# A change to a kernel

A Trainium2 kernel in raw Bass. Each change is traced through the code before it is run; then its result is given, and at the end why.

## The inputs

From the reference program:

~~~python
D_MODEL = 1024
BATCH = 1
SEQ = 256
DEPTH = 1
HEAD_DIM = 64
SWA_HEADS = 8
SWA_KV_HEADS = 2
SWA_WINDOW = 128
SWA_BLOCK = 128
RNN_WIDTH = D_MODEL
RNN_BLOCKS = 16
RNN_BLOCK_WIDTH = RNN_WIDTH // RNN_BLOCKS
RNN_CONV = 4
RGLRU_C = 8.0
MOBA_HEADS = 8
MOBA_BLOCK = 256
MOBA_TOPK = 3
NUM_BUCKETS = 32
MAX_DISTANCE = 2048
D_FF = 2816
FFN_CONV = 3
RMS_EPS = 1e-6
NEG_INF = -1e30
N_BRANCH = 3
SWA_Q = SWA_HEADS * HEAD_DIM
SWA_KV = SWA_KV_HEADS * HEAD_DIM
MOBA_W = MOBA_HEADS * HEAD_DIM
IN_WIDTHS = (SWA_Q, SWA_KV, SWA_KV, RNN_WIDTH, RNN_WIDTH, MOBA_W, MOBA_W, MOBA_W, N_BRANCH * D_MODEL)
IN_OFFSETS = tuple(sum(IN_WIDTHS[:i + 1]) for i in range(len(IN_WIDTHS) - 1))
D_IN = sum(IN_WIDTHS)
D_MIX = SWA_Q + RNN_WIDTH + MOBA_W
DEPTH_2 = 2
CHUNK = 64
MEM_LEN = 256
HEAD_GROUP = 64
A_WIDTH = 384
B_WIDTH = 320
C_WIDTH = 320
MIX_WIDTH = A_WIDTH + B_WIDTH + C_WIDTH
N_MIX_GROUPS = MIX_WIDTH // HEAD_GROUP
C_GROUPS = C_WIDTH // HEAD_GROUP
A_KERNEL = 31
X_HEADS = 4
def setup_inputs(seed=0):
    out = dict(first_inputs(seed))
    for name, value in second_inputs(seed + 1).items():
        if name != "x":
            out[name + "_2"] = value
    return out
def setup_inputs(seed=0):
    import zlib
    import numpy as np
    out = dict(_drawn_inputs(seed))
    spreads = {}
    factors = {'norm_mix': 2.819,
     'qnorm_a': 4.773,
     'knorm_a': 8.0,
     'sinks': 5.302,
     'rnn_conv_b': 4.051,
     'rnn_gate_a_b': 8.0,
     'rnn_gate_x_b': 8.0,
     'qnorm_c': 6.119,
     'knorm_c': 8.0,
     'ffn_conv_b': 4.348,
     'ln_a_g_2': 3.002,
     'ln_a_b_2': 3.082,
     'ln_c_g_2': 3.085,
     'ln_c_b_2': 4.079,
     'norm_x_g_2': 7.356,
     'norm_mem_g_2': 4.947,
     'norm_final_g_2': 8.449,
     'norm_ffn_g_2': 3.677}
    for name, (base, spread) in spreads.items():
        noise = np.random.default_rng([zlib.crc32(name.encode()), seed]).standard_normal(out[name].shape)
        drawn = base * np.exp(spread * noise) if base else spread * noise
        out[name] = __import__('jax').numpy.asarray(drawn.astype(out[name].dtype))
    for name, factor in factors.items():
        out[name] = (out[name] * factor).astype(out[name].dtype)
    return out
~~~

## The kernel

This version passes the check below. Parts that the changes do not touch are left out, as marked.

~~~python
from contextlib import ExitStack
import numpy as np
import concourse.bass as bass
from concourse import mybir
ALU = mybir.AluOpType
ACT = mybir.ActivationFunctionType
F32 = mybir.dt.float32
F32R = mybir.dt.float32r
U32 = mybir.dt.uint32
I32 = mybir.dt.int32
AX_X = mybir.AxisListType.X
P = 128
T = 256
TB = T // P
D = 1024
DC = D // P
# ... lines 17 to 23 left out
NE = 8
DE = 3584
JE = DE // 512
TAPS_A = 31
SLOT = 2048
RAW = 6
RING = 4
SPLIT = 3
BAND = 384
BAND_ROWS = 32
LATE_MODS = (20, 22, 23)
SPARE_MODS = {0: RING, 1: RING + 1, 21: RING, 22: RING + 1, 23: RING}
LATE_SPARE = (21, 22)
# ... lines 37 to 42 stand in the diff
       ("rnn_gate_a_b", 8), ("rnn_gate_x_b", 8), ("rnn_lambda", 8),
       ("ffn_conv_w", 132), ("ffn_conv_b", 44),
       ("norm_mix_g_2", 16), ("norm_x_g_2", 16), ("norm_mem_g_2", 16), ("norm_ffn_g_2", 16), ("norm_final_g_2", 8),
       ("conv_a_w_2", 186), ("conv_a_b_2", 6), ("ln_a_g_2", 6), ("ln_a_b_2", 6), ("mix_out_g_2", 16),
# ... lines 47 to 67 left out
NORM = {"mix": 0, "ffn": 1, "mix0": 2, "x0": 3, "ffn0": 4, "mix1": 5, "x1": 6, "ffn1": 7}
# ... lines 69 to 159 left out
def build_program(nc, w, onehot, out, bias_dram):
# ... lines 161 to 177 left out
    landed_at, total, size_of, plain_no, split_no, slot_of = {}, [0] * RAW, {}, {}, {}, []
# ... lines 179 to 201 left out
    n_split = len(split_no)
# ... lines 203 to 209 left out
    def moe_raw(k):
        return RING + k % RAW if k % RAW < RAW - RING else (ring_no + k % RAW - (RAW - RING)) % RING
    ctx = ExitStack()
    with ctx:
# ... lines 214 to 216 left out
        def sem(name):
            if name not in sems:
                sems[name] = ctx.enter_context(nc.semaphore(name))
            return sems[name]
        raw = sb("raw", [P, RAW, SLOT])
        whi = sb("whi", [P, SPLIT, SLOT], F32R)
        wlo = sb("wlo", [P, SPLIT, SLOT], F32R)
# ... lines 224 to 230 left out
        work = sb("work", [P, DC, T])
# ... lines 232 to 239 left out
        ident = sb("ident", [P, P])
# ... lines 241 to 246 left out
        pair = ctx.enter_context(nc.psum_tensor("pair", [P, PAIRS, 2, 512], F32))
        misc = ctx.enter_context(nc.psum_tensor("misc", [P, 4, 512], F32))
        banks = pair[:, :, :, :].rearrange("p a b c -> p (a b) c")
# ... lines 250 to 324 left out
        token_root, token_rs = tiny[:, 4, 0:2], tiny[:, 5, 0:2]
        hn_hi, hn_lo = [b[:, :, :].rearrange("p a b -> p (a b)").rearrange("p (i d) -> p i d", i=TB) for b in (hh, hl)]
# ... lines 327 to 333 left out
        h_hi = [ohf[:, 2 * D + b * 512:2 * D + (b + 1) * 512] for b in range(2)]
        h_lo = [olf[:, 2 * D + b * 512:2 * D + (b + 1) * 512] for b in range(2)]
# ... lines 336 to 355 left out
        def _(sp):
# ... lines 357 to 360 left out
            for _, slots, _ in groups:
                for parts, _ in slots:
                    if plain_no.get(n) in LATE_SPARE:
                        sp.wait_ge(sem("merged_f"), 4)
                    elif freed_by[n] is not None:
                        j = plain_no.get(freed_by[n])
                        if j is None:
                            sp.wait_ge(sem("lo_ready"), split_no[freed_by[n]] + 1)
# ... lines 369 to 373 left out
                    for src, c0, nc_, col, width, at_ in parts:
                        sp.dma_start(dst[:, c0:c0 + nc_, at_:at_ + width],
                                     src.rearrange("(c p) m -> p c m", p=P)[:, :, col:col + width])\
                          .then_inc(sem(f"landed{raw_of(n)}"), 16)
# ... lines 378 to 387 left out
            def load(E, e, k):
                r = moe_raw(k)
                sp.wait_ge(sem("lo_ready"), E * MOE_SLOTS + (n_split + k - RAW + 1))
                src, width = source(e, k % MOE_SLOTS)
                sp.dma_start(raw[:, r, :].rearrange("p (c m) -> p c m", m=width), src).then_inc(sem(f"landed{r}"), 16)
# ... lines 393 to 415 left out
        def _(pool):
# ... lines 417 to 494 left out
            for l in range(2):
# ... lines 496 to 498 left out
                pool.wait_ge(sem("h_lo"), DC * (NORM[f"mix{l}"] + 1))
# ... lines 500 to 515 left out
            pool.wait_ge(sem("h_lo"), DC * (NORM["x1"] + 1))
# ... lines 517 to 527 left out
        def _(act):
            st = {"hi": 0}
            def ahead(i):
                while st["hi"] <= min(i, n_split - 1):
                    i_, n = st["hi"], slot_of[st["hi"]]
                    st["hi"] += 1
                    act.wait_ge(sem(f"landed{raw_of(n)}"), landed_at[n])
                    if i_ >= SPLIT:
                        act.wait_ge(sem("slot_used"), i_ - SPLIT + 1)
                    size = size_of[n]
                    act.copy(whi[:, i_ % SPLIT, 0:size], raw[:, raw_of(n), 0:size]).then_inc(sem("hi_ready"), 1)
            def ahead_of(g, n=2):
                ahead(split_no[first_slot[g]] + n)
            def group(g):
                last = first_slot[g] + len(groups[g][1]) - 1
                ahead(split_no[last] + 2)
                act.wait_ge(sem("slot_used"), split_no[last] + 1)
                return pair[:, pair_seq[g] % PAIRS, :, 0:T]
            def norm(name, src, after, shift=None):
                k = NORM[name]
                for j in range(4):
# ... lines 549 to 551 left out
                    act.activation(work[:, 2 * j:2 * j + 2, :], src[:, 2 * j:2 * j + 2, :], ACT.Square).then_inc(sem("sq_ready"), 1)
# ... lines 553 to 557 left out
            def high(name, shift=None):
                k = NORM[name]
                for c in range(DC):
                    act.wait_ge(sem("h_scaled"), DC * k + c + 1)
                    if shift is None:
                        act.copy(hh[:, c], work[:, c]).then_inc(sem("h_hi"), 1)
                    else:
                        act.activation(hh[:, c], work[:, c], ACT.Identity, bias=mod[:, shift + c:shift + c + 1])\
                            .then_inc(sem("h_hi"), 1)
            act.wait_ge(sem("c_landed"), 16)
            act.activation(cact[:], cact[:], ACT.Silu).then_inc(sem("c_ready"), 1)
            for j in range(4):
                act.wait_ge(sem("x_turned"), j + 1)
                act.copy(xT[:, 2 * j:2 * j + 2, :], banks[:, j, :].rearrange("p (c t) -> p c t", c=2)).then_inc(sem("x_copied"), 1)
                act.wait_ge(sem("x_copied"), j + 1)
                act.activation(start_sq[:, 2 * j:2 * j + 2, :], xT[:, 2 * j:2 * j + 2, :], ACT.Square).then_inc(sem("sq_ready"), 1)
            def row_copy(i):
                act.wait_ge(sem("mod_direct"), i + 1)
                act.copy(mod_row(i)[1], mod_row(i)[0]).then_inc(sem("mod_row"), 1)
# ... lines 577 to 591 left out
            def split_group(g):
                ahead_of(g)
                act.wait_ge(sem("slot_used"), split_no[first_slot[g]] + 1)
# ... lines 595 to 602 left out
            for j, g in enumerate(stage_groups["xr"]):
                ps = split_group(g)
                act.copy(xrp[:, 2 * j:2 * j + 2, 3:3 + T], ps).then_inc(sem("act_read"), 1)
            for j, g in enumerate(stage_groups["yr"]):
                ps = split_group(g)
                act.copy(yg[:, 2 * j:2 * j + 2, :], ps).then_inc(sem("act_read"), 1)
# ... lines 609 to 629 left out
            def hidden_out(half):
                act.wait_ge(sem("rnn_ob"), half + 1)
                act.copy(oph[:, 4 + 4 * half:8 + 4 * half, :], work[:, 4 * half:4 * half + 4, :]).then_inc(sem("rnn_ob_hi"), 1)
# ... lines 633 to 635 left out
            for stage, dst in tiles:
                for j, g in enumerate(stage_groups[stage]):
# ... lines 638 to 645 left out
                    act.copy(dst[:, 2 * j:2 * j + 2, :], ps).then_inc(sem("act_read"), 1)
# ... lines 647 to 651 left out
            for j, g in enumerate(stage_groups["va"]):
                ps = split_group(g)
                act.copy(va, ps[:, :, 0:P]).then_inc(sem("act_read"), 1)
# ... lines 655 to 657 left out
            def values_out(j):
                ps = split_group(stage_groups["vc"][j])
                act.copy(vc[:, :, j * 256:(j + 1) * 256], ps).then_inc(sem("act_read"), 1)
# ... lines 661 to 669 left out
            def turned(h):
# ... lines 671 to 673 left out
                act.copy(pt_buf[h % 2], misc[:, 2, 0:384]).then_inc(sem("att_pt_sb"), 1)
            def out_high(i):
                act.wait_ge(sem("att_o"), 2 * i + 2)
                chunk = i if i < 4 else 8 + i
                act.copy(oph[:, chunk], att_bank(i)).then_inc(sem("att_out_hi"), 1)
# ... lines 679 to 697 left out
            for j in range(4):
                ahead_of(stage_groups["branch_c"][j])
                act.wait_ge(sem("merged_f"), j + 1)
                act.activation(oph[:, 16 + 2 * j:18 + 2 * j, :], mrg[:, j % 2], ACT.Copy, scale=0.5).then_inc(sem("merged_hi"), 1)
# ... lines 702 to 706 left out
            for j in range(FC + 2):
# ... lines 708 to 718 left out
                if j >= 2:
                    act.wait_ge(sem("u_ready"), j - 1)
                    act.copy(oph[:, j - 2], uf[:, (j - 2) % 3]).then_inc(sem("u_hi"), 1)
            for l in range(2):
# ... lines 723 to 735 left out
                act.copy(y8[:, 3:5, :], ps).then_inc(sem("act_read"), 1)
                ps = group(stage_groups[f"mix_bgcg{l}"][0])
                act.copy(y8[0:64, 5, :], ps[0:64, 0]).then_inc(sem("mix_bg2"), 1)
                act.copy(cg[:, 2, :], ps[:, 1]).then_inc(sem("act_read"), 1)
                ps = group(stage_groups[f"mix_cg{l}"][0])
                act.copy(cg[:, 0:2, :], ps).then_inc(sem("act_read"), 1)
# ... lines 742 to 754 left out
                def keys(j):
                    ps = group(stage_groups[f"xk{l}"][j])
                    act.copy(keys_at[0][:, 2 * j:2 * j + 2, :], ps).then_inc(sem("kvq_hi"), 1)
                def values(j):
                    ps = group(stage_groups[f"xv{l}"][j])
                    act.copy(values_at[0][:, :, j * 256:(j + 1) * 256], ps).then_inc(sem("kvq_hi"), 1)
# ... lines 761 to 766 left out
                for i in range(TB):
                    act.wait_ge(sem("v_turned"), 2 * l + i + 1)
                    act.copy(vtok[:, i, :], misc[:, 2 + i, 0:384]).then_inc(sem("spatial_ready"), 1)
                keys(2)
                act.wait_ge(sem("ws_turned"), l + 1)
                act.copy(wst[:, 0:4, :], misc[:, 0, :].rearrange("p (g j) -> p g j", g=4)).then_inc(sem("spatial_ready"), 1)
                act.copy(wst[:, 4, :], misc[:, 1, 0:P]).then_inc(sem("spatial_ready"), 1)
# ... lines 774 to 785 left out
                act.activation(work[:], y8, ACT.Square).then_inc(sem("mix_sq"), 1)
# ... lines 787 to 791 left out
                for c in range(DC):
                    act.wait_ge(sem("y_scaled"), DC * l + c + 1)
                    act.copy(hh[:, c], work[:, c]).then_inc(sem("y_hi"), 1)
                values(3)
                norm(f"x{l}", xT, f"mixout{l}")
                for j, g in enumerate(stage_groups[f"xq{l}"]):
                    ps = group(g)
                    act.copy(queries[0][:, 2 * j:2 * j + 2, :], ps).then_inc(sem("kvq_hi"), 1)
# ... lines 800 to 808 left out
                def x_out(h):
                    act.wait_ge(sem("x_o"), 4 * l + h + 1)
                    act.copy(hh[:, 2 * h:2 * h + 2, :], x_bank(l, h).rearrange("p (a b) -> p a b", a=2)).then_inc(sem("xo_hi"), 1)
                xexp(0)
                for h in range(4):
# ... lines 814 to 817 left out
                    act.copy(queries[0][:, 2 * h:2 * h + 2, :], misc[:, 2 + h % 2, :].rearrange("p (a b) -> p a b", a=2))\
# ... lines 819 to 822 left out
                if l == 0:
                    norm("ffn0", xT, "xo0")
                    ups2 = stage_groups["up2"]
                    for j in range(FC + 1):
                        if j < FC:
                            ps = group(ups2[j])
                            if j >= 3:
                                act.wait_ge(sem("dve_read"), reads_at[ups2[j - 3]])
                            act.activation(sg[:, j % 3], ps[:, 0], ACT.Silu).then_inc(sem("up2_silu"), 1)
# ... lines 832 to 837 stand in the diff
                for c in (2 * j, 2 * j + 1):
# ... lines 839 to 861 stand in the diff
                    act.copy(xg2_hi[:, 2 * b:2 * b + 2], banks[:, b, :].rearrange("p (c u s) -> p c u s", c=2, u=2)).then_inc(sem("m_xhi"), 1)
            def moe_expert(i, u, p):
                E = 2 * i + (u + NE * p)
                st["k"] = 2
                def upto(k):
                    while st["k"] <= k:
                        moe_hi(E, st["k"])
                        st["k"] += 1
                def hidden_hi(j):
                    act.wait_ge(sem("m_hT"), E * JE + (j + 1))
                    act.copy(h_hi[j % 2], misc[:, 0, :]).then_inc(sem("m_hhi"), 1)
                for j in range(JE):
                    upto(gate_last(j) + 2)
                    act.wait_ge(sem("slot_used"), E * MOE_SLOTS + (n_split + gate_last(j) + 1))
# ... lines 876 to 878 left out
                    if j == 4:
                        act.wait_ge(sem("m_ct"), E + 1)
                        act.copy(comb_t[u], misc[:, 1, 0:T]).then_inc(sem("m_c"), 1)
                        act.wait_ge(sem("m_yl"), E + 1)
                        act.copy(weigh_slot[:], misc[:, 1, T:T + 1]).then_inc(sem("m_w"), 1)
                upto(MOE_SLOTS - 2)
                hidden_hi(JE - 1)
                upto(MOE_SLOTS)
                if u == 1:
                    gathered_hi(i + (1 + (NE // 2 + 1) * p))
                upto(MOE_SLOTS + 1)
                act.wait_ge(sem("slot_used"), E * MOE_SLOTS + (n_split + MOE_SLOTS))
                act.wait_ge(sem("m_w"), E + 1)
                act.activation(ye_hi, misc[:, 2:4, :].rearrange("p a b -> p (a b)"), ACT.Copy, scale=weigh_slot[:])\
                    .then_inc(sem("m_yc"), 1)
            def moe_pass(p):
                gathered_hi((NE // 2 + 1) * p)
# ... lines 896 to 903 stand in the diff
            with act.If(over > 0):
                moe_pass(1)
            act.wait_ge(sem("moe_added"), 1)
            act.activation(work[:, 0:4, :].rearrange("p a b -> p (a b)"), x_acc[:, 0], ACT.Square, accum_out=tiny[:, 6, 0:1])\
# ... lines 908 to 911 left out
        def _(pe):
            def three(out_, w_hi, w_lo, x_hi, x_lo, start, stop, weights_move=False):
                for i, (a, b) in enumerate(((w_hi, x_hi), (w_hi, x_lo), (w_lo, x_hi))):
# ... lines 915 to 922 left out
            def dense_group(g, xh, xl, weights_move=False, width=256, chunk0=0, each_chunk=None):
# ... lines 924 to 927 left out
                for k, (_, nch) in enumerate(slots):
                    n = first_slot[g] + k
                    i = split_no[n]
                    pe.wait_ge(sem("lo_ready"), i + 1)
# ... lines 932 to 934 left out
                    for m, c in halves:
# ... lines 936 to 938 left out
                        wh, wl = whi[:, i % SPLIT, c * 256:(c + 1) * 256], wlo[:, i % SPLIT, c * 256:(c + 1) * 256]
                        start, stop = done + c == 0, k == len(slots) - 1 and c == nch - 1
                        if weights_move:
                            tok = slice(m * P, (m + 1) * P)
                            ins = three(pair[:, q, m, 0:width], wh[:, 0:width], wl[:, 0:width], xh[:, x, tok],
                                        xl[:, x, tok], start, stop, True)
# ... lines 945 to 947 left out
                    ins.then_inc(sem("slot_used"), 1)
# ... lines 949 to 955 left out
            def mod_product(j):
# ... lines 957 to 959 left out
                pe.wait_ge(sem(f"landed{raw_of(n)}"), landed_at[n])
# ... lines 961 to 983 left out
            def h_chunk(k):
                return lambda c: (sem("h_lo"), DC * k + c + 1)
# ... lines 986 to 1001 left out
            pe.transpose(misc[:, 1, 0:P], stage_rows[:, 0, :], ident[:]).then_inc(sem("pe_start"), 1)
# ... lines 1003 to 1012 left out
            for v in range(1, NV):
                pe.transpose(misc[:, 0, (v - 1) * P:v * P], stage_rows[:, v, :], ident[:]).then_inc(sem("pe_start"), 1)
# ... lines 1015 to 1133 left out
            for l in range(2):
                k0 = NORM[f"mix{l}"]
                first = True
                for stage in ("mixa", "mix_bg", "mix_bgcg", "mix_cg", "mix_bin", "mix_binuv", "mix_u", "mix_v"):
                    for g in stage_groups[f"{stage}{l}"]:
                        dense_group(g, hh, hl, each_chunk=h_chunk(k0) if first else None)
                        first = False
# ... lines 1141 to 1223 left out
                for h in range(4):
# ... lines 1225 to 1228 left out
                    for mc in range(2):
                        for i in range(TB):
                            at = mc * T + i * P
                            ins = pe.transpose(misc[:, 2 + h % 2, at:at + P], xp[:, b, i, mc * P:(mc + 1) * P], ident[:])
# ... lines 1233 to 1244 left out
                if l == 0:
                    into_norm("xo0", "ffn0", hh, hl, each_chunk=lambda c: (sem("xo_lo"), c // 2 + 1))
                    for i, g in enumerate(stage_groups["up2"]):
                        dense_group(g, hh, hl, each_chunk=h_chunk(NORM["ffn0"]) if i == 0 else None)
                    into_norm("down2", "mix1", oph, opl, each_chunk=lambda c: (sem("u2_lo"), c + 1))
            def routed(j):
                pe.wait_ge(sem("h_scaled"), DC * NORM["ffn1"] + 2 * j + 2)
                for c in (2 * j, 2 * j + 1):
                    for i in range(TB):
                        ins = pe.matmul(misc[:, 2 + i, 0:NE], work[:, c, i * P:(i + 1) * P], rw[:, c, :],
# ... lines 1255 to 1257 left out
                pe.wait_ge(sem("sq_ready"), 4 * NORM["ffn1"] + j + 1)
# ... lines 1259 to 1264 left out
            pe.wait_ge(sem("router_landed"), 16)
            for j, g in enumerate(stage_groups["xo1"]):
                dense_group(g, hh, hl, each_chunk=(lambda c: (sem("xo_lo"), 4 + c // 2 + 1)) if j == 0 else None)
# ... lines 1268 to 1278 stand in the diff
                    if c % 4 == 3:
                        ins.then_inc(sem("x_turned"), 1)
            pe.wait_ge(sem("top_gap"), 1)
# ... lines 1282 to 1285 left out
            pe.matmul(misc[:, 0, 0:NE], tri, sel[:, 0], start=True, stop=True)
            pe.matmul(misc[:, 0, NE:2 * NE], tri, sel[:, 1], start=True, stop=False)
            pe.matmul(misc[:, 0, NE:2 * NE], ones[:], sel[:, 0], start=False, stop=True)
            pe.matmul(misc[:, 0, 16:16 + NE], ones[:], sel[:, 0], start=True, stop=False)
# ... lines 1290 to 1299 stand in the diff
                            for i in range(TB):
                                ins = pe.matmul(banks[:, b, c * T:(c + 1) * T], part[:, i, f:f + P],
                                                place[:, i].rearrange("p u s -> p (u s)"), start=(k == 0 and i == 0), stop=(k == 1 and i == 1))
                    ins.then_inc(sem("m_x"), 1)
            def scatter(r, dst, cb, E):
                pe.wait_ge(sem("m_yc"), E)
                pe.wait_ge(sem("m_yl"), E)
                pe.wait_ge(sem("m_c"), E)
                tok, cols = slice((r // 2) * P, (r // 2 + 1) * P), slice((r % 2) * 512, (r % 2 + 1) * 512)
                pe.matmul(dst, comb_t[cb][:, tok], ye_hi[:, cols], start=True, stop=False)
                pe.matmul(dst, comb_t[cb][:, tok], ye_lo[:, cols], start=False, stop=True).then_inc(sem("m_s"), 1)
            def moe_expert(i, u, p):
                E, S, G = 2 * i + (u + NE * p), 2 * i + (u + (NE + 1) * p), i + (NE // 2 + 1) * p
                def gate_or_up(j, kind):
                    for half in range(2):
                        k = (0 if j == 0 else 6 * j - 2) + 2 * kind + half
                        q = (n_split + k) % SPLIT
                        if j == 0 and kind == 0:
                            pe.wait_ge(sem("m_xlo"), G * 4 + (2 * half + 2))
                        pe.wait_ge(sem("lo_ready"), E * MOE_SLOTS + (n_split + k + 1))
                        for c in range(4):
                            x = slice((4 * half + c) * P, (4 * half + c + 1) * P)
                            col = slice(c * 512, (c + 1) * 512)
                            ins = three(pair[:, j % 2, kind, :], whi[:, q, col], wlo[:, q, col], xg_hi[u][:, x], xg_lo[u][:, x],
                                        half == 0 and c == 0, half == 1 and c == 3, True)
                        ins.then_inc(sem("slot_used"), 1)
                def turn(j):
                    pe.wait_ge(sem("m_mul"), E * JE + (j + 3))
                    for c in range(4):
                        ins = pe.transpose(misc[:, 0, c * P:(c + 1) * P], sh[:, j % 2, c * P:(c + 1) * P], ident[:])
                    ins.then_inc(sem("m_hT"), 1)
                def down(j, halves=(0, 1)):
                    pe.wait_ge(sem("m_hlo"), E * JE + (j + 1))
                    if j == 0:
                        pe.wait_ge(sem("x_copied"), 4 + 4)
                        pe.wait_ge(sem("m_yc"), E + 1)
                        pe.wait_ge(sem("m_yl"), E + 1)
                    for half in halves:
                        k = (6 * j + 8 if j < JE - 1 else 6 * j + 4) + half
                        q = (n_split + k) % SPLIT
                        pe.wait_ge(sem("lo_ready"), E * MOE_SLOTS + (n_split + k + 1))
                        for c in range(2):
                            x = slice((2 * half + c) * P, (2 * half + c + 1) * P)
                            for m in range(2):
                                col = slice(c * D + m * 512, c * D + (m + 1) * 512)
                                ins = three(misc[:, 2 + m, :], whi[:, q, col], wlo[:, q, col], h_hi[j % 2][:, x], h_lo[j % 2][:, x],
                                            j == 0 and half == 0 and c == 0, j == JE - 1 and half == 1 and c == 1, True)
                        ins.then_inc(sem("slot_used"), 1)
                for j in range(JE):
                    pe.wait_ge(sem("m_mul"), E * JE + (max(j, 1) + 1))
# ... lines 1350 to 1352 left out
                    if j in SCATTER_AT:
                        r = SCATTER_AT.index(j)
                        pe.wait_ge(sem("m_added"), S * 4 + (r + 4))
                        if r == 2:
                            pe.wait_ge(sem("m_c"), E + 2)
                            pe.wait_ge(sem("m_w"), E + 1)
                        scatter(r, misc[:, 1, :], 1 - u, E + 1)
                    gate_or_up(j, 1)
                    if j == JE - 1:
# ... lines 1362 to 1366 left out
                    if j == 3:
                        pe.wait_ge(sem("m_gw"), E + 1)
                        pe.wait_ge(sem("m_added"), S * 4 + 6)
                        for i_ in range(TB):
                            pe.transpose(misc[:, 1, i_ * P:(i_ + 1) * P], place[:, i_, u, :].bitcast(F32), ident[:])
                        for i_ in range(TB):
                            ins = pe.matmul(misc[:, 1, T:T + 1], place[:, i_, u, :].bitcast(F32), weigh[:, i_:i_ + 1],
                                            start=(i_ == 0), stop=(i_ == TB - 1))
                        ins.then_inc(sem("m_ct"), 1)
                if u == 1:
# ... lines 1377 to 1383 stand in the diff
                pe.wait_ge(sem("m_xlo"), 4 * (NE // 2 + 1) * (p + 1))
                for r in range(4):
                    scatter(r, banks[:, r, :], 1, NE * (p + 1) + 1)
# ... lines 1387 to 1389 left out
            with pe.If(over > 0):
                pe.wait_ge(sem("m_added"), 4 * (NE + 1) + 4)
                moe_pass(1)
        @block.vector
        def _(dve):
# ... lines 1395 to 1399 left out
            def ahead(i):
                while st["lo"] <= min(i, n_split - 1):
                    i_, n = st["lo"], slot_of[st["lo"]]
                    st["lo"] += 1
                    dve.wait_ge(sem("hi_ready"), i_ + 1)
                    size = size_of[n]
                    dve.tensor_tensor(wlo[:, i_ % SPLIT, 0:size], raw[:, raw_of(n), 0:size],
                                      whi[:, i_ % SPLIT, 0:size].bitcast(F32), ALU.subtract).then_inc(sem("lo_ready"), 1)
            def ahead_of(g, n=2):
                ahead(split_no[first_slot[g]] + n)
            def group(g):
                last = first_slot[g] + len(groups[g][1]) - 1
                ahead(split_no[last] + 2)
                dve.wait_ge(sem("slot_used"), split_no[last] + 1)
# ... lines 1414 to 1416 left out
            def low(dst, src, hi, name):
                dve.tensor_tensor(dst, src, hi.bitcast(F32), ALU.subtract).then_inc(sem(name), 1)
            def norm(name, src, gains, shift=None):
                k = NORM[name]
# ... lines 1421 to 1426 left out
                def lowered(c):
                    dve.wait_ge(sem("h_hi"), DC * k + c + 1)
                    if shift is None:
                        low(hl[:, c], work[:, c], hh[:, c], "h_lo")
                    else:
                        dve.scalar_tensor_tensor(hl[:, c], work[:, c], mod[:, shift + c:shift + c + 1],
                                                 hh[:, c].bitcast(F32), ALU.add, ALU.subtract).then_inc(sem("h_lo"), 1)
# ... lines 1434 to 1439 left out
            def mod_slot(j):
                n = mod_slots[j]
                dve.wait_ge(sem(f"landed{raw_of(n)}"), landed_at[n])
# ... lines 1443 to 1512 left out
            def gated(t):
                dve.wait_ge(sem("rnn_i"), t + 1)
                dve.tensor_tensor(work[:, t], work[:, t], xc[:, t % 2], ALU.mult).then_inc(sem("rnn_ix"), 1)
# ... lines 1516 to 1541 left out
            def rnn_scan(half):
# ... lines 1543 to 1552 left out
                dve.tensor_tensor(work[:, q, :], wm, yg[:, q, :], ALU.mult).then_inc(sem("rnn_ob"), 1)
# ... lines 1554 to 1602 left out
            def gated_branch(j, k):
                g = stage_groups[("branch_a", "branch_b", "branch_c")[k]][j]
                dve.wait_ge(sem("slot_used"), split_no[first_slot[g]] + 1)
# ... lines 1606 to 1644 left out
            for j, g in enumerate(stage_groups["branch_c"]):
# ... lines 1646 to 1653 left out
                dve.scalar_tensor_tensor(opl[:, 16 + 2 * j:18 + 2 * j, :], mrg[:, j % 2], 0.5,
                                         oph[:, 16 + 2 * j:18 + 2 * j, :].bitcast(F32), ALU.mult, ALU.subtract).then_inc(sem("merged_lo"), 1)
            for j, g in enumerate(stage_groups["w_out"]):
# ... lines 1657 to 1686 left out
                    low(opl[:, j - 2], uf[:, (j - 2) % 3], oph[:, j - 2], "u_lo")
                if j == 2:
                    modulation(20, 24)
# ... lines 1690 to 1695 stand in the diff
            for l in range(2):
                norm(f"mix{l}", xT, lambda c: col("norm_mix_g_2", DC * l + c))
                dve.wait_ge(sem("mix_padded"), l + 1)
                for t, g in enumerate(stage_groups[f"mixa{l}"]):
# ... lines 1700 to 1725 left out
                for c in range(DC):
                    dve.wait_ge(sem("mem_hi"), DC * l + c // 2 * 2 + 2)
                    dve.scalar_tensor_tensor(opl[:, c], misc[:, c // 2, (c % 2) * T:(c % 2 + 1) * T], vec[:, mg + c:mg + c + 1],
                                             oph[:, c].bitcast(F32), ALU.mult, ALU.subtract).then_inc(sem("mem_lo"), 1)
# ... lines 1730 to 1798 left out
                for c in range(DC):
                    dve.wait_ge(sem("y_spread"), 4 * l + c // 2 + 1)
                    dve.scalar_tensor_tensor(work[:, c], y8[:, c], col("mix_out_g_2", DC * l + c),
                                             misc[:, c // 2, (c % 2) * T:(c % 2 + 1) * T], ALU.mult, ALU.mult).then_inc(sem("y_scaled"), 1)
                for c in range(DC):
                    dve.wait_ge(sem("y_hi"), DC * l + c + 1)
                    low(hl[:, c], work[:, c], hh[:, c], "y_lo")
                memory_low("xv", 3)
                for j, g in enumerate(stage_groups[f"mixout{l}"]):
                    add_plain(g, j)
                norm(f"x{l}", xT, lambda c: col("norm_x_g_2", DC * l + c))
                for j, g in enumerate(stage_groups[f"xq{l}"]):
# ... lines 1811 to 1833 left out
                    low(queries[1][:, 2 * h:2 * h + 2, :], misc[:, 2 + h % 2, :].rearrange("p (a b) -> p a b", a=2),
                        queries[0][:, 2 * h:2 * h + 2, :], "x_pt_lo")
                    if h >= 1:
                        x_out_low(h - 1)
# ... lines 1838 to 1843 stand in the diff
                    for j in range(FC + 1):
                        if j < FC:
                            ps = group(ups2[j])
                            dve.wait_ge(sem("up2_silu"), j + 1)
# ... lines 1848 to 1853 left out
                    for j, g in enumerate(stage_groups["down2"]):
                        add_plain(g, j)
            ahead(n_split - 1)
            dve.wait_ge(sem("moe_consts"), 3)
            dve.wait_ge(sem("logits_done"), 1)
            link(dve.tensor_copy(logit[:], misc[:, 2:4, 0:NE]))
# ... lines 1860 to 1862 left out
            link(dve.tensor_tensor(topw[:, :, 0], best[:, :, 1], best[:, :, 0], ALU.subtract))
            dve.wait_ge(sem("root_ready"), ROOTS.index("ffn1") + 1)
            link(dve.reciprocal(token_rs, token_root))
            dve.tensor_tensor(topw[:, :, 0], topw[:, :, 0], token_rs, ALU.mult).then_inc(sem("top_gap"), 1)
            link(dve.tensor_copy(topw[:, :, 2:4], besti[:, :, 0:2]))
            for i in range(TB):
                for k in range(2):
                    ins = dve.tensor_scalar(pick[:, k, i], iota[:, 0:NE], topw[:, i, 2 + k:3 + k], None, ALU.is_equal)
# ... lines 1871 to 1873 left out
            link(dve.reciprocal(topw[:, :, 3], topw[:, :, 2]))
            link(dve.tensor_tensor(topw[:, :, 2], topw[:, :, 1], topw[:, :, 3], ALU.mult))
            for i in range(TB):
# ... lines 1877 to 1885 stand in the diff
            tokens_low(1)
            dve.wait_ge(sem("picked"), 1)
            dve.wait_ge(sem("ranked"), 1)
            link(dve.memset(rankm[:], -1e4))
            link(dve.scalar_tensor_tensor(rankm[:, :, 0:NE], misc[:, 0, 0:TB * NE].rearrange("p (i e) -> p i e", i=TB), 1.0,
                                          pick[:, 0], ALU.add, ALU.mult))
            link(dve.tensor_scalar(rankm[:, :, 0:NE], rankm[:, :, 0:NE], -1.0, None, ALU.add))
            def zeroed(t):
# ... lines 1894 to 1903 stand in the diff
                return ins
            def added(S, r, src):
                dve.wait_ge(sem("m_s"), S * 4 + (r + 1))
                part = x_acc[:, r // 2, (r % 2) * 512:(r % 2 + 1) * 512]
                dve.tensor_tensor(part, src, part, ALU.add).then_inc(sem("m_added"), 1)
            def gathered_lo(G):
                for b in range(4):
                    dve.wait_ge(sem("m_xhi"), G * 4 + (b + 1))
                    low(xg2_lo[:, 2 * b:2 * b + 2], banks[:, b, :].rearrange("p (c u s) -> p c u s", c=2, u=2),
                        xg2_hi[:, 2 * b:2 * b + 2], "m_xlo")
            def moe_expert(i, u, p):
                e = 2 * i + u
                E, S = 2 * i + (u + NE * p), 2 * i + (u + (NE + 1) * p)
                st["k"] = 2
                def upto(k):
                    while st["k"] <= k:
                        moe_lo(E, st["k"])
                        st["k"] += 1
                def hidden_lo(j):
                    dve.wait_ge(sem("m_hhi"), E * JE + (j + 1))
                    low(h_lo[j % 2], misc[:, 0, :], h_hi[j % 2], "m_hlo")
                for j in range(JE):
# ... lines 1926 to 1930 left out
                    if j == 5 and u == 1:
                        dve.wait_ge(sem("m_ct"), E + 1)
# ... lines 1933 to 1935 left out
                    dve.wait_ge(sem("slot_used"), E * MOE_SLOTS + (n_split + gate_last(j) + 3))
                    dve.wait_ge(sem("m_sil"), E * JE + (j + 1))
# ... lines 1938 to 1940 left out
                hidden_lo(JE - 1)
                upto(MOE_SLOTS)
                if u == 1:
                    gathered_lo(i + (1 + (NE // 2 + 1) * p))
                upto(MOE_SLOTS + 1)
                dve.wait_ge(sem("m_yc"), E + 2)
                dve.scalar_tensor_tensor(ye_lo, misc[:, 2:4, :].rearrange("p a b -> p (a b)"), weigh_slot[:], ye_hi.bitcast(F32),
                                         ALU.mult, ALU.subtract).then_inc(sem("m_yl"), 1)
            def moe_pass(p):
                if p:
                    dve.tensor_scalar(rankm[:, :, 0:NE], rankm[:, :, 0:NE], -float(P), None, ALU.add).then_inc(sem("pass_ready"), 1)
# ... lines 1952 to 1956 left out
                gathered_lo((NE // 2 + 1) * p)
# ... lines 1958 to 1960 left out
                with dve.Fori(0, NE // 2) as i:
                    for u in range(2):
                        moe_expert(i, u, p)
                for r in range(4):
                    added((NE + 1) * p + NE, r, banks[:, r, :])
            dve.wait_ge(sem("hn_turned"), 4)
            placed(0, 0)
# ... lines 1968 to 1981 stand in the diff
                moe_pass(1)
                dve.wait_ge(sem("m_added"), 8 * (NE + 1) + 4)
            dve.wait_ge(sem("m_added"), 4 * (NE + 1) + 4)
            dve.memset(small[:, 1, 3:4], 0.0).then_inc(sem("moe_added"), 1)
            dve.wait_ge(sem("moe_added"), 1)
            dve.tensor_tensor_reduce(work[:, 4:8, :].rearrange("p a b -> p (a b)"), x_acc[:, 1], x_acc[:, 1], 1.0, 0.0, ALU.mult, ALU.add,
                                     tiny[:, 6, 1:2]).then_inc(sem("fin_sq"), 1)
            dve.wait_ge(sem("root_ready"), len(ROOTS) + 1)
            link(dve.reciprocal(token_rs, token_root))
            dve.wait_ge(sem("router_landed"), 32)
            for q in range(4):
                i, cols = q // 2, slice((q % 2) * 512, (q % 2 + 1) * 512)
                dve.scalar_tensor_tensor(x_acc[:, i, cols], x_acc[:, i, cols], token_rs[:, i:i + 1], final_gain[:, cols], ALU.mult, ALU.mult)\
# ... lines 1995 to 2021 left out
~~~

## The check

Each version is built for the chip and then run in the instruction-level simulator with its race detector on. The run must end, and the outputs must be finite and agree with the reference within bounds. A version can fail by a data race, a semaphore race, a deadlock, NaN or inf, wrong values, a read of memory that it has not written, or a refusal by the build. The simulator fills memory that was never written with NaN and refuses most reads of bytes that still belong to an earlier tile. The race detector takes semaphore waits and drains, with what follows from them, as order. Queue order serves between TensorE's matmuls and transposes, except in the row-tile case below; on another engine it does not order a compute instruction's write after an earlier compute instruction's read, whatever the distance. It also counts as data races, when nothing orders them, two engines on one PSUM bank and 32-partition quadrant, reads included; two matmuls from different row tiles of one tiling mode into one bank and quadrant; and two Pool instructions in which different Q7 cores both read or both write the same 16 partitions, the cores being counted from each operand's start partition. A wait on an engine's compute instruction covers its earlier compute instructions. Most reads of SBUF or PSUM bytes last written under another tensor's name are refused, padding included.

## Change 1, to the kernel above

~~~diff
--- before.py
+++ after.py
@@ -37,6 +37,7 @@
 PAIRS = 2
 MOE_SLOTS = 6 * JE
 SCATTER_AT = (1, 2, 5, 6)
+TOKEN_PARTS = (0, 2, 1, 3)
 QA, KA, VA, XR, YR, QC, KC, VC, GL = 0, 512, 640, 768, 1792, 2816, 3328, 3840, 4352
 A_VAL, A_GATE, B_GATE, C_GATE, B_IN, C_U, C_V = 0, 384, 768, 1088, 1408, 1728, 2048
 VEC = [("b_mod", 48), ("norm_mix", 8), ("norm_ffn", 8), ("rnn_conv_w", 32), ("rnn_conv_b", 8),
@@ -832,6 +833,11 @@
                         if j >= 1:
                             act.wait_ge(sem("dve_read"), reads_at[ups2[j - 1]])
                             act.copy(oph[:, j - 1], uf[:, (j - 1) % 3]).then_inc(sem("u2_hi"), 1)
+            def moe_hi(E, k):
+                r, q = moe_raw(k), (n_split + k) % SPLIT
+                act.wait_ge(sem(f"landed{r}"), E * (16 * JE) + (total[r] + 16 * (k // RAW + 1)))
+                act.wait_ge(sem("slot_used"), E * MOE_SLOTS + (n_split + k - SPLIT + 1))
+                act.copy(whi[:, q, :], raw[:, r, :]).then_inc(sem("hi_ready"), 1)
             for j, g in enumerate(stage_groups["xo1"]):
                 ahead(split_no[first_slot[g]] + 2)
                 act.wait_ge(sem("dve_read"), reads_at[g])
@@ -839,23 +845,20 @@
                     gain_at = VROW["norm_ffn_g_2"] + DC + c
                     act.activation(work[:, c], xT[:, c], ACT.Copy, scale=vec[:, gain_at:gain_at + 1]).then_inc(sem("h_scaled"), 1)
                 act.activation(router_sq[:, 2 * j:2 * j + 2, :], xT[:, 2 * j:2 * j + 2, :], ACT.Square).then_inc(sem("sq_ready"), 1)
+                if j in (1, 2):
+                    moe_hi(0, j - 1)
             act.wait_ge(sem("squares_summed"), SUMS.index("ffn1") + 1)
             act.activation(token_root, misc[:, 0:2, 0], ACT.Sqrt, bias=consts[:, 0:1], scale=1.0 / D).then_inc(sem("root_ready"), 1)
             ahead(n_split - 1)
             act.wait_ge(sem("top_gap"), 1)
             act.activation(topw[:, :, 1], topw[:, :, 0], ACT.Exp).then_inc(sem("top_exp"), 1)
-            for q in range(4):
-                act.wait_ge(sem("hn_turned"), q + 1)
+            for n, q in enumerate(TOKEN_PARTS):
+                act.wait_ge(sem("hn_turned"), n + 1)
                 act.activation(hn_hi[:, q // 2, (q % 2) * 512:(q % 2 + 1) * 512], banks[:, q, :], ACT.Copy,
                                scale=token_rs[:, q // 2:q // 2 + 1]).then_inc(sem("h_hi"), 1)
             for q in range(4):
                 act.wait_ge(sem("x_turned"), 4 + q + 1)
                 act.copy(x_acc[:, q // 2, (q % 2) * 512:(q % 2 + 1) * 512], misc[:, 2 + q % 2, :]).then_inc(sem("x_copied"), 1)
-            def moe_hi(E, k):
-                r, q = moe_raw(k), (n_split + k) % SPLIT
-                act.wait_ge(sem(f"landed{r}"), E * (16 * JE) + (total[r] + 16 * (k // RAW + 1)))
-                act.wait_ge(sem("slot_used"), E * MOE_SLOTS + (n_split + k - SPLIT + 1))
-                act.copy(whi[:, q, :], raw[:, r, :]).then_inc(sem("hi_ready"), 1)
             def gathered_hi(G):
                 for b in range(4):
                     act.wait_ge(sem("m_x"), G * 4 + (b + 1))
@@ -896,8 +899,6 @@
                 with act.Fori(0, NE // 2) as i:
                     for u in range(2):
                         moe_expert(i, u, p)
-            moe_hi(0, 0)
-            moe_hi(0, 1)
             moe_pass(0)
             act.wait_ge(sem("overflow_known"), 1)
             over = act.value_load(flag[0:1, 0:1], min_val=0, max_val=1)
@@ -1268,11 +1269,11 @@
                 if j >= 1:
                     routed(j - 1)
             routed(3)
-            for i in range(TB):
-                for c in range(DC):
-                    ins = pe.transpose(banks[:, 2 * i + c // 4, (c % 4) * P:(c % 4 + 1) * P], work[:, c, i * P:(i + 1) * P], ident[:])
-                    if c % 4 == 3:
-                        ins.then_inc(sem("hn_turned"), 1)
+            for q in TOKEN_PARTS:
+                for c in range(4):
+                    cc, tok = 4 * (q % 2) + c, slice((q // 2) * P, (q // 2 + 1) * P)
+                    ins = pe.transpose(banks[:, q, c * P:(c + 1) * P], work[:, cc, tok], ident[:])
+                ins.then_inc(sem("hn_turned"), 1)
             def x_turned(i):
                 for c in range(DC):
                     ins = pe.transpose(misc[:, 2 + c // 4, (c % 4) * P:(c % 4 + 1) * P], xT[:, c, i * P:(i + 1) * P], ident[:])
@@ -1290,10 +1291,11 @@
             pe.matmul(misc[:, 0, 16:16 + NE], ones[:], sel[:, 1], start=False, stop=True).then_inc(sem("ranked"), 1)
             pe.wait_ge(sem("x_copied"), 4 + 2)
             x_turned(1)
-            pe.wait_ge(sem("h_lo"), DC * NORM["ffn1"] + 4)
-            def gather(G):
+            def gather(G, first=False):
                 pe.wait_ge(sem("m_gt"), G + 1)
                 for b in range(4):
+                    if first:
+                        pe.wait_ge(sem("h_lo"), DC * NORM["ffn1"] + 2 * (b // 2) + 2)
                     for c in range(2):
                         f = (2 * b + c) * P
                         for k, part in enumerate((hn_hi, hn_lo)):
@@ -1377,7 +1379,7 @@
                     gather(G + 1)
                 down(JE - 1)
             def moe_pass(p):
-                gather((NE // 2 + 1) * p)
+                gather((NE // 2 + 1) * p, first=p == 0)
                 with pe.Fori(0, NE // 2) as i:
                     for u in range(2):
                         moe_expert(i, u, p)
@@ -1690,6 +1692,10 @@
             ahead_of(stage_groups["down"][0])
             for j, g in enumerate(stage_groups["down"]):
                 add_modulated(g, j, 40)
+            def moe_lo(E, k):
+                r, q = moe_raw(k), (n_split + k) % SPLIT
+                dve.wait_ge(sem("hi_ready"), E * MOE_SLOTS + (n_split + k + 1))
+                dve.tensor_tensor(wlo[:, q, :], raw[:, r, :], whi[:, q, :].bitcast(F32), ALU.subtract).then_inc(sem("lo_ready"), 1)
             def add_plain(g, j):
                 ps = group(g)
                 dve.tensor_tensor(xT[:, 2 * j:2 * j + 2, :], ps, xT[:, 2 * j:2 * j + 2, :], ALU.add).then_inc(sem("dve_read"), 1)
@@ -1838,6 +1844,8 @@
                 x_out_low(3)
                 for j, g in enumerate(stage_groups[f"xo{l}"]):
                     add_plain(g, j)
+                    if l == 1 and j in (1, 2):
+                        moe_lo(0, j - 1)
                 if l == 0:
                     norm("ffn0", xT, lambda c: col("norm_ffn_g_2", c))
                     ups2 = stage_groups["up2"]
@@ -1877,9 +1885,10 @@
                 link(dve.tensor_scalar(comb[:, i], pick[:, 0, i], topw[:, i, 3:4], None, ALU.mult))
                 link(dve.scalar_tensor_tensor(comb[:, i], pick[:, 1, i], topw[:, i, 2:3], comb[:, i], ALU.mult, ALU.add))
             dve.tensor_tensor(pick[:, 0], pick[:, 0], pick[:, 1], ALU.add).then_inc(sem("picked"), 1)
-            def tokens_low(q):
+            def tokens_low(n):
+                q = TOKEN_PARTS[n]
                 part = (slice(None), q // 2, slice((q % 2) * 512, (q % 2 + 1) * 512))
-                dve.wait_ge(sem("h_hi"), DC * NORM["ffn1"] + q + 1)
+                dve.wait_ge(sem("h_hi"), DC * NORM["ffn1"] + n + 1)
                 dve.scalar_tensor_tensor(hn_lo[part], banks[:, q, :], token_rs[:, q // 2:q // 2 + 1], hn_hi[part].bitcast(F32),
                                          ALU.mult, ALU.subtract).then_inc(sem("h_lo"), 1)
             tokens_low(0)
@@ -1894,10 +1903,6 @@
                 n = t.shape[-1] // P
                 return dve.tensor_scalar(t.rearrange("p (c m) -> p c m", m=P), ones[:].unsqueeze(1).to_broadcast([P, n, P]), 0.0,
                                          None, ALU.mult)
-            def moe_lo(E, k):
-                r, q = moe_raw(k), (n_split + k) % SPLIT
-                dve.wait_ge(sem("hi_ready"), E * MOE_SLOTS + (n_split + k + 1))
-                dve.tensor_tensor(wlo[:, q, :], raw[:, r, :], whi[:, q, :].bitcast(F32), ALU.subtract).then_inc(sem("lo_ready"), 1)
             def placed(e, u):
                 for i in range(TB):
                     ins = dve.tensor_scalar(place[:, i, u], iota, rankm[:, i, bass.ds(e, 1)], None, ALU.is_equal)
@@ -1968,14 +1973,12 @@
             placed(1, 1).then_inc(sem("m_gt"), 1)
             tokens_low(2)
             tokens_low(3)
-            moe_lo(0, 0)
             dve.memset(small[:, 1, 0:1], 0.0).then_inc(sem("m_c"), 1)
             dve.memset(small[:, 1, 1:2], 0.0).then_inc(sem("m_mul"), 2)
             dve.memset(small[:, 1, 2:3], 0.0).then_inc(sem("m_added"), 4)
             link(dve.tensor_reduce(small[:, 0, 0:1], misc[:, 0, 16:16 + NE], AX_X, ALU.max))
             link(dve.tensor_scalar(small[:, 0, 1:2], small[:, 0, 0:1], float(P), None, ALU.is_gt))
             dve.tensor_copy(flag[0:1, 0:1], small[0:1, 0, 1:2]).then_inc(sem("overflow_known"), 1)
-            moe_lo(0, 1)
             moe_pass(0)
             over = dve.value_load(flag[0:1, 0:1], min_val=0, max_val=1)
             with dve.If(over > 0):
~~~

### Trace

1. The hunks in order:
- Constants: `TOKEN_PARTS = (0, 2, 1, 3)` is added.
- ACT, before the xo1 loop: `moe_hi` is defined earlier. It touches `whi`, `raw`, `landed{r}`, `slot_used` and `hi_ready`.
- ACT, xo1 loop: `moe_hi(0, j - 1)` is added at j = 1, 2. The `hn_hi` copies take `banks[:, q]` in the order 0, 2, 1, 3, on `hn_turned` n+1. The old `moe_hi` definition goes.
- ACT, end: the two `moe_hi` calls before `moe_pass(0)` go.
- PE: the transposes into `banks` are issued in the order 0, 2, 1, 3.
- PE: the single wait `h_lo` +4 goes. `gather(G, first)` waits per b for `2 * (b // 2) + 2`.
- PE: `moe_pass` passes `first=p == 0`.
- DVE: `moe_lo` is defined earlier, and called with l == 1 at j = 1, 2 after `add_plain`.
- DVE: `tokens_low(n)` maps n to q. The old `moe_lo` definition and calls go.

2. Moved `moe_hi`, count order. `hi_ready` is positional, so every ordinary split slot must be issued before slot n_split. An xo1 group has 8 input chunks of 256 columns, which is one slot of 2048, and there are 4 groups. If xo1 is the last split stage, its slots are n_split-4 to n_split-1. The stage list itself is left out, but the `ahead(n_split - 1)` lines after it fit. At j=1 `ahead(split_no[first_slot[g]] + 2)` is `ahead(n_split - 1)`, so all ordinary slots are issued. `moe_hi(0, 0)` then makes `hi_ready` n_split+1, the value that `moe_lo(0, 0)` awaits. `moe_hi(0, 1)` at j=2 gives n_split+2. The count closes.

3. Can `moe_hi` overwrite a `whi` slot still in use? For k=0 the slot is n_split % 3, last held by slot n_split-3 (xo1 group 1). The wait `slot_used` >= n_split-2 covers groups 0 and 1. For k=1 it waits n_split-1, which covers group 2. `wlo` is written after `hi_ready` n_split+k+1, which ACT reached only after the same `slot_used` wait, so it is covered too. Raw buffers are `moe_raw(0)` = 4 and `moe_raw(1)` = 5, guarded by `landed4` and `landed5` at `total[r] + 16`. The reload for k=6 waits `lo_ready` n_split+1, so it follows both reads of raw 4.

4. Deadlock through the moved calls? ACT at j=1 waits `dve_read` for group 1. DVE posts that in `add_plain(g, 1)` before `moe_lo(0, 0)`. ACT then issues `moe_hi(0, 0)`, whose `slot_used` wait needs PE to finish group 1, which DVE already saw. DVE proceeds to group 2, whose `lo_ready` was issued by `ahead` at j=1. At j=2 the same holds with group 2. The load of raw 4 and 5 in SP's printed form waits `lo_ready` n_split-5 and n_split-4, values already reached. No cycle appears. `moe_expert` still starts at `st["k"] = 2`, so k = 0, 1 of expert 0 are done once.

5. Transposes. For q=2: `cc` = 0..3 and `tok` = 128..255, into bank 2. For q=1: `cc` = 4..7 and `tok` = 0..127, into bank 1. These equal the old `2 * i + c // 4`. `hn_turned` rises to 1 with bank 0, 2 with bank 2, 3 with bank 1, 4 with bank 3. ACT waits n+1 and reads bank `TOKEN_PARTS[n]`, which agrees. Earlier readers of the banks are the xo1 adds. `routed(3)` waits all of `h_scaled`, which ACT posts after `dve_read` of group 3, so they are closed.

6. DVE `tokens_low(n)`: n=0 reads bank 0, n=1 bank 2, n=2 bank 1, n=3 bank 3. `h_hi` n+1 stands for the matching ACT copy, and the index into `hn_lo` uses the mapped q. `h_lo` +1 means bank 0 has been read, +2 bank 2, +3 bank 1, +4 bank 3.

7. Gather inputs. `f = (2 * b + c) * P` gives columns 0..511 for b = 0, 1, and 512..1023 for b = 2, 3, over both token blocks i. Columns 0..511 are parts 0 and 2, ready at `h_lo` +2. The rest are parts 1 and 3, ready at +4. The per-b wait `2 * (b // 2) + 2` gives 2, 2, 4, 4. The reads of `hn_hi` and `hn_lo` are therefore covered.

8. Gather outputs. The destination is `banks[:, b, c * T:(c + 1) * T]`, the same four banks that hold the transposed tokens. Is each bank free when b writes it?
- b=0: bank 0, waits +2, DVE's read of bank 0 is +1. Free.
- b=1: bank 1, waits +2, DVE's read of bank 1 is `tokens_low(2)`, +3. Not covered.
- b=2: bank 2, waits +4, its read is +2. Free.
- b=3: bank 3, waits +4. Free.

9. Does another wait cover DVE's read of bank 1? PE waits before b=1 are:
- `x_copied` >= 6. ACT posts these after its four `hn_hi` copies, so ACT's read of bank 1 is finished, but they say nothing of DVE.
- `m_gt` >= 1. DVE posts it in `placed(1, 1).then_inc(sem("m_gt"), 1)`, and the next line is `tokens_low(2)`. The increment therefore precedes the read.
- `top_gap`, and the `picked`/`ranked` exchange, lie earlier on DVE than `tokens_low(1)` or near it. `tokens_low(2)` comes after the m_gt increment.
- `h_lo` +2 is posted by `tokens_low(1)`.

The body of `gather` is fully printed, from its waits to the matmul, and so are the DVE lines from `m_gt` to `tokens_low(3)`. Nothing stands between. The old `h_lo` +4 wait before the gather was the one that protected bank 1.

10. Effect. After `m_gt`, DVE starts `tokens_low(2)`, reading 512 columns of bank 1 as `banks[:, 1, :]` on all partitions. PE issues eight matmuls for b=0 and then writes bank 1 with `start` set. No semaphore orders the two. The Trainium skill's PSUM page says TensorE writing and VectorE reading one bank and quadrant at once is a `PSUM_COLLISION` with wrong data on the reader, and that bank access must be semaphore-guarded. The check counts an unordered pair as a data race. If DVE happens to be late, `hn_lo` would also get gathered values; that is a consequence of the same missing edge.

11. Remaining places. Later gathers (`first` False) follow `m_mul` and `m_added` waits not altered here. In pass 1 `hn_lo` is long complete. `m_c`, `m_mul` and `m_added` memsets keep their order after `tokens_low(3)`. The `lo_ready` waits of PE for k = 0, 1 are met earlier, which is harmless.

12. Weighing. The moved splits close by `slot_used` and `ahead(n_split - 1)`, the reordered reads by +2 and +4. The one open place is bank 1: the gather's b=1 write needs `h_lo` +3 and has +2, on every schedule. It is met at the first gather, before any value reaches an output. The forecast is a data race between PE's matmul into `banks[:, 1]` and DVE's read in `tokens_low(2)`.

Verdict before the run: it fails with a data race (chance of passing: 3 in 100).

### Result

The version failed with a data race.

~~~text
PsumBankConflict: PSUM bank conflict (core 0): PE WRITE(pair) and the earlier DVE READ(pair) both use PSUM bank 1, partitions 0-31, and nothing orders them: the earlier instruction is DVE instruction #1372 and engine PE is only synchronized with DVE instructions through #1371.
Prior Instruction I-19931 : DVE TensorScalarPtr wait:S[h_hi]>=59 out=[dt.float32r@hl_set+512:[[2048, 128], [1, 512]]] in=[dt.float32@pair_set+512:[[2048, 128], [1, 512]], dt.float32@tiny_set+40:[[64, 128], [1, 1]], dt.float32@hh_set+512:[[2048, 128], [1, 512]]] op0=AluOpType.mult reverse0=False op1=AluOpType.subtract reverse1=False apply_transpose=False is_tensor_scalar_addr=False is_scalar_tensor_tensor=True is_tensor_tensor_scan=False negate_second_output=False  update:S[h_lo]++1
Current Instruction I-13984 :  PE Matmult wait:S[h_lo]>=58 out=[dt.float32@pair_set+512:[[2048, 128], [1, 256]]] in=[dt.float32r@oph_set+4608:[[6144, 128], [1, 256]], dt.float32r@hh_set+256:[[2048, 128], [1, 128]]] start_tensor_calc=True stop_tensor_calc=False tile_size=(128, 128) tile_position=(0, 0) 
~~~

## Trying a fix

Steps 8 and 9 found it. DVE #1372, waiting `h_hi` >= 59, is `tokens_low(2)` on bank 1; PE's `h_lo` >= 58 covers only #1371. Bank 1 needs 59. Waiting `min(b + 2, 4)` supplies that and leaves the other banks' counts unchanged.

~~~diff
--- before.py
+++ after.py
@@ -1296,5 +1296,5 @@
                 for b in range(4):
                     if first:
-                        pe.wait_ge(sem("h_lo"), DC * NORM["ffn1"] + 2 * (b // 2) + 2)
+                        pe.wait_ge(sem("h_lo"), DC * NORM["ffn1"] + min(b + 2, 4))
                     for c in range(2):
                         f = (2 * b + c) * P
~~~

The waits become 58, 59, 60, 60, so each bank's last DVE read and the parts its product needs are complete. DVE posts 59 and 60 without waiting for `m_x`, and `h_hi` comes from earlier ACT copies, so no cycle arises. The remaining risk is a second fault hidden behind this stop, in left-out storage shared by the early gather outputs or in the moved splits; the printed counts speak against it. Chance of passing: 92 in 100.

The patched version passed the check.

The run confirms that waits of 58, 59, 60 and 60 order the first gather for this check; the patched version was not run on a chip. The patch cures the fault and adds only bank 1's missing edge, giving up the overlap of b=1 with `tokens_low(2)`.

The cause's "covers only #1371" is false: `h_lo` 58 comes from `tokens_low(1)`, well before. The instruction just before `tokens_low(2)` is `placed(1, 1)`, whose `m_gt` PE awaits.

## Why change 1 failed

The deciding rule is the Trainium skill's PSUM page, which the check applies: a TensorE write and a VectorE read on one bank and quadrant need a semaphore between them. By that page an overlap on a chip raises `PSUM_COLLISION` and mostly gives the reader wrong data; a late read would take gathered values (not run). Before the change, the single wait for all four `h_lo` increments protected bank 1.

The trace in hindsight. The forecast was right. Step 8 decided it by asking, for each b, whether the output bank had been read; step 9 ruled out `m_gt` and `x_copied` as cover. Both steps hold.

Steps 2 and 3 rested on left-out lines for the split stage order and the one slot per xo1 group. The patched version keeps the early `moe_hi` and `moe_lo` calls, the part order and the waits of +2, +4 and +4 at b = 0, 2 and 3, so its pass bears out steps 2, 3 and 7, and step 4's finding of no cycle, for this check. One detail of step 4 is false: by step 2's count group 2 holds slot n_split-2, which `ahead` on DVE already reaches before j = 1, not at j = 1. The finding does not depend on it. The trace named no second fault, and none showed.

To carry over. When one wait is split into per-part waits and the consumer writes into the PSUM banks its inputs were evacuated from, check each new count twice: that the inputs are ready, and that every reader of that output bank, in the quadrants written, has finished. After reordering the parts, recount which bank each increment frees.
